# A change to a kernel

A Trainium2 kernel in raw Bass. Each change is traced through the code before it is run; then its result is given, and at the end why.

## The inputs

From the reference program:

~~~python
D_MODEL = 1024
BATCH = 1
SEQ = 512
DEPTH = 1
DEC_BATCH = 8
DEC_SEQ = 4
PAST_LEN = 4096
PAGE_SIZE = 128
H_A = 4
DV_A = D_MODEL // H_A
DK_A = DV_A // 2
CHUNK = 64
F_BIAS_LO = 3.0
F_BIAS_HI = 6.0
V_DIM = 128
H_B = D_MODEL // V_DIM
NOPE_DIM = 128
ROPE_DIM = 64
Q_LORA = 256
KV_LORA = 128
ROPE_THETA = 10000.0
Q_BLOCK = 128
SM_SCALE = (NOPE_DIM + ROPE_DIM) ** -0.5
D_FF = 2816
EPS = 1e-6
POOL_NUM = 5
POOL_DEN = 4
IN_SPLITS = (H_A * DK_A, H_A * DK_A, H_A * DV_A, H_A, H_A, H_A * DV_A, Q_LORA, KV_LORA, ROPE_DIM, D_MODEL, D_MODEL)
IN_COLS = 2 * H_A * DK_A + 2 * H_A * DV_A + 2 * H_A + Q_LORA + KV_LORA + ROPE_DIM + 2 * D_MODEL
kernel_name = "mlstm_mla_macaron_sandwich_step"
~~~

The reference program's inputs, by name, type and shape:

~~~text
x_prompt: float32 [1, 512, 1024]
x_sample: float32 [8, 4, 1024]
cache_kv_latent: float32 [1, 320, 128, 128]
cache_k_rope: float32 [1, 320, 128, 64]
state_mlstm_C: float32 [1, 8, 4, 256, 128]
state_mlstm_n: float32 [1, 8, 4, 128]
state_mlstm_m: float32 [1, 8, 4]
page_table: int32 [8, 32]
norm_ffn1_pre: float32 [1, 1024]
norm_ffn1_post: float32 [1, 1024]
w_ffn1_gu: float32 [1, 1024, 5632]
w_ffn1_down: float32 [1, 2816, 1024]
norm_mix_pre: float32 [1, 1024]
norm_mix_post: float32 [1, 1024]
w_in: float32 [1, 1024, 5576]
b_gates: float32 [1, 8]
w_uq: float32 [1, 256, 1536]
norm_q_lat: float32 [1, 256]
norm_kv_lat: float32 [1, 128]
w_uk: float32 [1, 128, 8, 128]
w_uv: float32 [1, 128, 8, 128]
norm_mlstm_h: float32 [1, 1024]
w_out: float32 [1, 1024, 1024]
norm_ffn2_pre: float32 [1, 1024]
norm_ffn2_post: float32 [1, 1024]
w_ffn2_gu: float32 [1, 1024, 5632]
w_ffn2_down: float32 [1, 2816, 1024]
~~~

## The kernel

This version passes the check below. Parts that the changes do not touch are left out, as marked.

~~~python
from contextlib import ExitStack
import concourse.bass as bass
from concourse import mybir
F32 = mybir.dt.float32
F32R = mybir.dt.float32r
I32 = mybir.dt.int32
ACT = mybir.ActivationFunctionType
ALU = mybir.AluOpType
AX = mybir.AxisListType
P = 128
D = 1024
KD = D // P
SEQ = 512
NB, TS = 8, 4
NS = NB * TS
T = SEQ + NS
# ... lines 17 to 20 left out
HB = 8
ROPE = 64
# ... lines 23 to 33 left out
SBUF_START, SBUF_END = 16512, 229344
UNIT = 11 * P
# ... lines 36 to 51 left out
K_ID, K_PERM, K_MT, K_MQ, K_COS, K_SIN, K_BM, K_SMQ, K_SEL, K_SMT, K_OH = (
# ... lines 53 to 88 left out
class Ring:
    def __init__(self, banks):
        self.banks, self.n, self.at = banks, 0, {}
# ... lines 92 to 101 left out
    def bank(self, name):
        return self.banks[self.at[name][0] % 2]
# ... lines 104 to 106 left out
    def filled(self, name, trip=0):
        return self.index(name, trip) + 1
    def taken(self, name, trip=0):
        return self.index(name, trip) + 1
def layer(nc, xT, w_gu1, w_dn1, w_in, w_out, w_gu2, w_dn2, w_pair, w_uv, vecs_d, consts_d, c0, m0_d, pages_d,
# ... lines 112 to 115 left out
    with ExitStack() as ctx:
        def sem(name):
            return ctx.enter_context(nc.semaphore(name))
        cursor = [SBUF_START]
        def size(shape):
            n = 4
            for s in shape[1:]:
                n *= s
            return (n + 31) // 32 * 32
        def at(name, shape, where, dt=F32):
            assert where + size(shape) <= SBUF_END, (name, where + size(shape) - SBUF_END)
            return nc.alloc_sbuf_tensor_at(name, shape, dt, offset=where)
        def put(name, shape, dt=F32):
            t = at(name, shape, cursor[0], dt)
            cursor[0] += size(shape)
            return t
        RAW_AT = cursor[0]
        raw = put("w_raw", [P, 2, UNIT])
        raw_r, raw_f = at("w_raw_r", [P, 2 * UNIT], RAW_AT, F32R), at("w_raw_f", [P, 2 * UNIT], RAW_AT)
        W_HI_AT = cursor[0]
        whi = put("w_hi", [P, 2, UNIT], F32R)
        W_LO_AT = cursor[0]
        wlo = put("w_lo", [P, 2, UNIT], F32R)
        w_pair1 = [at(f"w_pair1{i}", [P, 2 * QW], b + size([P, UNIT])) for i, b in enumerate((W_HI_AT, W_LO_AT))]
        GT_AT = cursor[0]
        gt = put("gt", [P, 2, T])
        SG_AT = cursor[0]
        sg = put("sg", [P, 2, T])
# ... lines 144 to 150 stand in the diff
        rt = put("rt", [P, T])
        rpre = put("rpre", [P, T])
        s2_lo = at("s2_lo", [P, QW], cursor[0], F32R)
        rpost = put("rpost", [P, T])
        s1_lo = at("s1_lo", [P, QW], cursor[0], F32R)
        tmp = put("tmp", [P, T])
# ... lines 157 to 160 left out
        X_AT = cursor[0]
        xhi = put("x_hi", [P, KD, T], F32R)
        XL_AT = cursor[0]
        xlo = put("x_lo", [P, KD, T], F32R)
        y_ffn = at("y_ffn", [P, KD, T], XL_AT)
        pair_w = at("pair_w", [P, 7, 2, QW], X_AT, F32R)
        pair_s = at("pair_s", [P, 3, QW], X_AT + size([P, 14 * QW]))
        assert X_AT + size([P, 17 * QW]) <= cursor[0]
        Z_AT = cursor[0]
# ... lines 170 to 178 left out
        W4LO_AT = cursor[0]
        w4lo = [at("w4_lo0", [P, KD // 2 * P], RT_AT, F32R), put("w4_lo1", [P, KD // 2 * P], F32R)]
        cursor[0] = Z_AT
        pg = [put("pg0", [P, 4, 4, PGW]), put("pg1", [P, 4, 4, PGW])]
        PG_END = cursor[0]
# ... lines 184 to 186 left out
        OL_AT = cursor[0]
        olat = put("olat", [P, HB, T])
        W_AT = cursor[0]
# ... lines 190 to 192 left out
        wp_odd = at("wp_odd", [P, 1024], cursor[0])
        probT = put("probT", [P, 2, SEQ])
        CQ_AT = cursor[0]
        cqlo = at("cq_lo", [P, 2, T], cursor[0], F32R)
# ... lines 197 to 207 stand in the diff
        ptab = put("ptab", [1, NB * NPG], I32)
        sst = put("sst", [P, 32])
# ... lines 210 to 212 left out
        OA_AT = cursor[0]
        o_acc = put("o_acc", [P, P])
        o_fin = put("o_fin", [P, P])
        qxs = at("qxs", [P, 3 * NS], OA_AT)
        rs1 = at("rs1", [P, NS], OA_AT + size([P, P]))
        rs2 = at("rs2", [P, NS], OA_AT + size([P, P]) + size([P, NS]))
        cursor[0] = OL_AT
        rowt = put("rowt", [4, 6, T])
        ifraw = put("ifraw", [4, 2, T])
        cursor[0] = W_AT
        rows = put("rows", [P, T])
        ckvraw = put("ckvraw", [P, T])
# ... lines 225 to 231 stand in the diff
        pt = put("pt", [P, NT, SEQ])
        hn = put("hn", [P, NT + 1, DV])
        st = put("st", [P, NB * 257])
        assert cursor[0] <= PG_END
        cursor[0] = W_AT
# ... lines 237 to 246 left out
        wuv = put("wuv", [P, HB * P])
        assert cursor[0] <= CQ_AT
        cursor[0] = CQ_AT
# ... lines 250 to 268 left out
        A = Ring([ctx.enter_context(nc.psum_tensor(f"bank_a{i}", [P, 512], F32)) for i in range(2)])
# ... lines 270 to 303 left out
        a_ready, a_read = sem("a_ready"), sem("a_read")
# ... lines 305 to 312 left out
        vchain, achain, pchain = sem("vchain"), sem("achain"), sem("pchain")
# ... lines 314 to 317 left out
        head0_landed = sem("head0_landed")
        hl_clear, hl_high, hl_split = sem("hl_clear"), sem("hl_high"), sem("hl_split")
# ... lines 320 to 326 stand in the diff
            sem("rtok_scaled"), sem("nmd_ready"), sem("e_ready"), sem("qpad_ready"), sem("akb_ready"))
        ss_ready, rs_ready, hs_ready = sem("ss_ready"), sem("rs_ready"), sem("hs_ready")
        st_landed, st_out = sem("st_landed"), sem("st_out")
        small_out = sem("small_out")
# ... lines 331 to 343 stand in the diff
            sem("sum_made"), sem("form_made"), sem("pair_hi"), sem("pair_split"), sem("pair_used"))
        first_kept, part_taken, gate_done = sem("first_kept"), sem("part_taken"), sem("gate_done")
# ... lines 346 to 353 left out
        cos, sin = consts[:, K_COS:K_COS + T], consts[:, K_SIN:K_SIN + T]
# ... lines 355 to 371 left out
        SQ_ADDED = dict(f1pre=0, f1post=8, mpre=14, mpost=26, f2pre=32, f2post=44)
# ... lines 373 to 377 left out
        def f32(ap):
            return ap.bitcast(F32)
# ... lines 380 to 470 left out
        HI_FIRST = [A11, A12, A22, S1, S2, S4, S3]
# ... lines 472 to 490 left out
        def _(sp):
# ... lines 492 to 542 left out
            def weight_stage(name, start=0):
# ... lines 544 to 557 left out
                lo = 1 if start else 0
# ... lines 559 to 580 left out
            def dense(n):
                for _ in range(n):
                    next(feed, None)
# ... lines 584 to 588 left out
            sp.dma_start(wp[:], w_pair[0]).then_inc(pair_landed[0], 16)
# ... lines 590 to 607 left out
            for p in range(HB // 2):
                dense(18)
                if p < 3:
                    sp.wait_ge(a_ready, A.filled(f"qls{p}"))
# ... lines 612 to 621 stand in the diff
            sp.dma_start(pm_out, sml[0:4, 49:50]).then_inc(small_out, 16)
            sp.dma_start(sm_out, sml[0:4, 56:64]).then_inc(small_out, 16)
# ... lines 624 to 633 left out
            for p in range(HB // 2):
                if p == 0:
                    dense(12)
                if p + 1 < HB // 2:
                    sp.wait_ge(a_ready, A.filled(f"ql{p}1"))
                    sp.dma_start(wp[:], w_pair[p + 1]).then_inc(pair_landed[0], 16)
# ... lines 640 to 652 left out
            sp.wait_ge(v_read, V.taken(f"o{HB - 1}"))
# ... lines 654 to 685 left out
            sp.dma_start(pC_out, pC[:]).then_inc(small_out, 16)
# ... lines 687 to 692 left out
                sp.dma_start(yT[:, 4 * j:4 * j + 4, HALF[0]], x[:, 4 * j:4 * j + 4, HALF[0]]).then_inc(x_out, 16)
            for j in range(4):
# ... lines 695 to 701 stand in the diff
                if A.earlier(name, trip) is not None:
                    pe.wait_ge(a_read, A.earlier(name, trip))
                return A.bank(name)
# ... lines 705 to 708 left out
            def unit(U, slot, G, pair, hi, lo, tiles, first, last, ready=None, ready_at=0):
# ... lines 710 to 712 left out
                for n, k in enumerate(tiles):
                    if ready is not None:
                        pe.wait_ge(ready, ready_at + n + 1)
                    for term, (w, v) in enumerate(((whi, hi), (whi, lo), (wlo, hi))):
# ... lines 717 to 760 left out
            def first_three(name, norm):
# ... lines 762 to 771 left out
                def step(j, s):
                    k, cols = steps[s]
                    hi, lo = tile_of(j, k)
# ... lines 775 to 1009 left out
            def dense(n):
                for _ in range(n):
                    next(feed, None)
# ... lines 1013 to 1029 left out
            pe.wait_ge(lat_ready, 1)
            blocks(bank_a("ct"), tiles_of(ckvT)).then_inc(a_ready, 1)
            nc.tensor.transpose(bank_a("cts")[0:NS, 0:P], ckvT[:, SEQ:T], ident).then_inc(a_ready, 1)
            dense(24)
            pe.wait_ge(cq_ready, 2)
            for p in range(HB // 2):
# ... lines 1036 to 1047 left out
                b = bank_a(f"qls{p}")
# ... lines 1049 to 1055 left out
            blocks(bank_a("rw"), tiles_of(rows)).then_inc(a_ready, 1)
            four_times(bank_a("rws"), rows[:, SEQ:T]).then_inc(a_ready, 1)
            dense(48)
            def query(p, m):
                pe.wait_ge(wp_split, p + 1)
# ... lines 1061 to 1075 stand in the diff
                if p < HB // 2:
                    if h % 2 and late:
                        latent_queries(p)
                    else:
                        query(p, 2 * (h % 2) + late)
            def two_scores(h, i):
# ... lines 1082 to 1098 stand in the diff
                    .then_inc(a_ready, 1)
            def values(h, i):
# ... lines 1101 to 1167 left out
            pe.wait_ge(a_read, A.taken(f"qls{HB // 2 - 1}"))
            pe.wait_ge(qs_done, HB // 2)
# ... lines 1170 to 1175 left out
            for p in range(HB // 2):
                if p % 2 == 0:
                    sample_new(PER * (p // 2))
                for h in (2 * p, 2 * p + 1):
# ... lines 1180 to 1189 left out
                    next_query(h, 0)
# ... lines 1191 to 1197 left out
                    turn(h, 3)
                    values(h, 2)
# ... lines 1200 to 1208 stand in the diff
            def head_first(h):
                if h:
# ... lines 1211 to 1214 left out
                nc.tensor.matmul(bank_a(f"bm{h}")[:, 0:SEQ], sel_hl[:, h, :], rows_hl[:],
                                 start=True, stop=True).then_inc(a_ready, 1)
                b = bank_a(f"bs{h}")
                nc.tensor.matmul(b[:, 0:NS], sel[:, h, :], rows2[0:4, SEQ:T], start=True, stop=True)
                nc.tensor.matmul(b[:, NS:72], sel[:, h, :], sml[0:4, 0:40], start=True, stop=True).then_inc(a_ready, 1)
            def head_keys(h):
                k = qk[:, h % 2, 1, :]
                blocks(bank_a(f"kt{h}"), tiles_of(k)).then_inc(a_ready, 1)
                four_times(bank_a(f"kts{h}"), k[:, SEQ:T]).then_inc(a_ready, 1)
# ... lines 1224 to 1272 left out
            def head_out(h):
# ... lines 1274 to 1278 left out
                blocks(bank_a(f"hs{h}"), [hn[:, NT, a * P:(a + 1) * P] for a in range(2)]).then_inc(a_ready, 1)
# ... lines 1280 to 1308 left out
            pe.wait_ge(v_read, V.taken(f"o{HB - 1}"))
# ... lines 1310 to 1383 left out
        def _(act):
            own = [0]
            def link(ins):
                own[0] += 1
                ins.then_inc(achain, 1)
                act.wait_ge(achain, own[0])
# ... lines 1390 to 1448 left out
            def inverse_half(name, out, width, a):
                act.wait_ge(a_ready, A.filled(f"{name}{a}"))
# ... lines 1451 to 1453 left out
            def inverse_root(name, out, width):
                for a in range(2):
                    act.wait_ge(a_ready, A.filled(f"{name}{a}"))
# ... lines 1457 to 1487 left out
            def pair_weight_hi(s, n):
                hi, _ = pair_weight(s, n)
# ... lines 1490 to 1607 left out
            def down(name, norm):
                u0, q = STAGE[name][0], DN_STAGE[name]
                def form_hi(n):
                    hi, _, raw_ = h_form(n)
# ... lines 1612 to 1615 left out
                    nc.scalar.activation(hi, raw_, ACT.Copy).then_inc(hf_hi, 1)
# ... lines 1617 to 1694 left out
            def take_values(h, a):
                act.wait_ge(vt_ready, 2 * h + a + 1)
                if h >= 2:
                    act.wait_ge(a_ready, A.filled(f"hs{h - 2}"))
# ... lines 1699 to 1714 left out
            def dense(n):
                for _ in range(n):
                    next(feed, None)
# ... lines 1718 to 1721 left out
            for n, src in enumerate((ckvraw[:], cq[:, 0, :], cq[:, 1, :])):
                nc.scalar.activation(lsq[:, n, :], src, ACT.Square).then_inc(lat_sq, 1)
            dense(24)
            for name, out, width in (("lat", rt, P), ("latq", rpost, 2 * P)):
                inverse_root(name, out, width)
            dense(24)
            act.wait_ge(row_abs, 1)
            link(nc.scalar.activation(rowt[:, 1, :], rowt[:, 1, :], ACT.Exp, scale=-1.0))
# ... lines 1730 to 1736 stand in the diff
            act.wait_ge(a_ready, A.filled("cts"))
            nc.scalar.activation(ckvtok[0:NS, NT, :], A.bank("cts")[0:NS, 0:P], ACT.Copy).then_inc(a_read, 1)
            act.wait_ge(cq_ready, 2)
            nc.scalar.activation(cqhi[:, :, 0:SEQ], cq[:, :, 0:SEQ], ACT.Copy).then_inc(cq_hi, 1)
            dense(24)
            for p in range(HB // 2):
                act.wait_ge(a_ready, A.filled(f"qs{p}"))
# ... lines 1744 to 1747 left out
                act.wait_ge(a_ready, A.filled(f"qls{p}"))
# ... lines 1749 to 1758 left out
            for i, at_col in ((0, 50), (1, 48)):
                half = slice(i * SEQ // 2, (i + 1) * SEQ // 2)
# ... lines 1761 to 1764 left out
            act.wait_ge(a_ready, A.filled("rw"))
            nc.scalar.activation(rtok[:, 0:NT, :], A.bank("rw")[:].rearrange("p (i n) -> p i n", i=NT)[:, :, 0:96],
                                 ACT.Copy).then_inc(a_read, 1)
            act.wait_ge(a_ready, A.filled("rws"))
            nc.scalar.activation(rtok[:, NT, :], A.bank("rws")[:, 0:96], ACT.Copy).then_inc(a_read, 1)
            def split_pair(p):
# ... lines 1771 to 1789 stand in the diff
                    if h % 2 and late:
# ... lines 1791 to 1796 stand in the diff
                act.wait_ge(a_ready, A.filled(f"sc{h}{i}"))
                nc.scalar.activation(piece(i), A.bank(f"sc{h}{i}")[:, 0:(i + 1) * P], ACT.Copy).then_inc(a_read, 1)
            def expo(h, i):
                act.wait_ge(mx_ready, 4 * h + i + 1)
                nc.scalar.activation(piece(i), piece(i), ACT.Exp, scale=SM,
                                     bias=sst[:, 4 + i:5 + i], accum_out=sst[:, 8 + i:9 + i]).then_inc(ex_ready, 1)
            def turned(h, i):
                act.wait_ge(a_ready, A.filled(f"tr{h}{i}"))
# ... lines 1805 to 1818 left out
            def sample_turned(m):
# ... lines 1820 to 1823 left out
                    nc.scalar.activation(probT[0:NS, m % 2, 0:P], o_bank[0:NS, 0:P], ACT.Copy).then_inc(turn_read, 1)
                else:
# ... lines 1826 to 1831 stand in the diff
            for m in range(3):
                query(0, m)
# ... lines 1834 to 1836 left out
            for p in range(HB // 2):
                if p % 2 == 0:
                    sample_new(PER * (p // 2))
                for h in (2 * p, 2 * p + 1):
# ... lines 1841 to 1850 left out
                    if h == HB - 1:
# ... lines 1852 to 1854 left out
                        nc.scalar.activation(rows_hl[0:4, :], rows2[0:4, 0:SEQ], ACT.Copy).then_inc(hl_high, 1)
                    if h % 2 == 0 and p + 1 < HB // 2:
# ... lines 1857 to 1862 left out
                    next_query(h, 0)
                    dense(13)
                    turned(h, 2)
                    sample_exp(m1)
# ... lines 1867 to 1875 stand in the diff
                if h:
                    act.wait_ge(a_read, A.taken(f"hs{h - 1}"))
                nc.scalar.activation(nmb[:], A.bank(f"bm{h}")[:], ACT.Copy).then_inc(a_read, 1)
                act.wait_ge(a_ready, A.filled(f"bs{h}"))
                if h:
                    act.wait_ge(a_read, A.taken(f"u{h - 1}{NB - 1}"))
                nc.scalar.activation(smp[:], A.bank(f"bs{h}")[:, 0:72], ACT.Copy).then_inc(a_read, 1)
            def head_keys(h):
                act.wait_ge(a_ready, A.filled(f"kt{h}"))
# ... lines 1885 to 1892 left out
                act.wait_ge(a_ready, A.filled(f"kts{h}"))
# ... lines 1894 to 1961 left out
            for m in range(KD):
                if m != 1:
                    next_unit("out", m // 4, m % 4 if m else 1, n)
                if m == 0:
                    act.wait_ge(a_ready, A.filled(f"u{HA - 1}{NB - 1}"))
# ... lines 1967 to 1989 left out
        def _(dve):
            own = [0]
            def link(ins):
                own[0] += 1
                ins.then_inc(vchain, 1)
                dve.wait_ge(vchain, own[0])
            def loop_link(trip, per, k, ins):
                ins.then_inc(vchain, 1)
                dve.wait_ge(vchain, trip * per + (own[0] + k))
            def lo_part(U, slot, tiles):
                dve.wait_ge(w_hi, U + 1)
                nc.vector.tensor_tensor(wlo[:, slot, 0:tiles * P], raw[:, slot, 0:tiles * P],
                                        f32(whi[:, slot, 0:tiles * P]), ALU.subtract).then_inc(w_split, 1)
            def lo_of_first(name, j):
# ... lines 2004 to 2010 left out
                hi, out = (w3hi[:], w3lo[:]) if j == 0 else (whi[:, j - 2, 0:KD * P], wlo[:, j - 2, 0:KD * P])
                nc.vector.tensor_tensor(out, raw[:, j % 2, 0:KD * P], f32(hi), ALU.subtract).then_inc(w_split, 1)
            def take_raw(name, n):
                dve.wait_ge(w_used, STAGE[name][0] + 1)
                nc.vector.tensor_copy(halves(tmp[:]), acc[0 if name == "in" else 1][:, :, 0:HT]).then_inc(raw_read, 1)
# ... lines 2016 to 2029 left out
            def add_half(norm, m, a):
                first, n_ = BY_HALF[norm]
                n, at_ = SQ_ADDED[norm] + m, first + n_ * a + m - KD + n_
                dve.wait_ge(half_squared, at_ + 1)
                dve.wait_ge(sq_added, SQ_ADDED[norm] + KD - n_)
                if at_ > first:
                    dve.wait_ge(half_added, at_)
                nc.vector.tensor_tensor(accq[:, HALF[a]], accq[:, HALF[a]], sq[:, n % 2, HALF[a]], ALU.add)\
                    .then_inc(half_added, 1)
            def norm_in(norm, gain, fresh=None):
                name = dict(f1pre="gu1", mpre="in", f2pre="gu2")[norm]
                steps = STEPS[norm]
                def add_step(s):
                    k, cols = steps[s]
                    dve.wait_ge(vchain, own[0])
                    nc.vector.tensor_tensor(x[:, k, cols], x[:, k, cols], tmp[:, cols], ALU.add).then_inc(x_new, 1)
                if norm == "f2pre":
                    lo_of_first(name, 1)
                for s in range(len(steps) + 1):
                    new = s < len(steps) and fresh is not None
                    if new:
# ... lines 2051 to 2058 left out
                        nc.vector.tensor_tensor(tmp[:, cols], y[:, k, cols], rpost[:, cols], ALU.mult).then_inc(vchain, 1)
# ... lines 2060 to 2063 left out
                    if s:
# ... lines 2065 to 2067 left out
                        nc.vector.scalar_tensor_tensor(out=xlo[:, k, cols], in0=x[:, k, cols],
                                                       scalar=vecs[:, gain + k:gain + k + 1], in1=f32(xhi[:, k, cols]),
                                                       op0=ALU.mult, op1=ALU.subtract).then_inc(x_split, 1)
# ... lines 2071 to 2089 left out
            def pair_lo_part(name, s, n):
                g = NP * GU_STAGE[name] + s
                hi, lo = pair_weight(s, n)
                dve.wait_ge(pair_hi, 7 * g + n + 1)
                nc.vector.tensor_tensor(lo, pair_form(s, n), f32(hi), ALU.subtract).then_inc(pair_split, 1)
            def pair_sum(name, s, n):
# ... lines 2096 to 2108 left out
                else:
                    if s >= 2:
                        dve.wait_ge(pair_split, 7 * (g - 1) + S3 + 1)
                    nc.vector.tensor_tensor(pair_form(s, S3), a11, a21, ALU.subtract).then_inc(sum_made, 1)
            def pair_difference(name, s, n):
                g = NP * GU_STAGE[name] + s
                a11, a12, _, _ = pair_halves(s)
                if n == S2:
# ... lines 2117 to 2120 left out
                    nc.vector.tensor_tensor(pair_form(s, S2), pair_form(s, S1), a11, ALU.subtract).then_inc(form_made, 1)
                else:
                    dve.wait_ge(sum_made, 2 * g + 2)
                    dve.wait_ge(form_made, 2 * g + 1)
                    nc.vector.tensor_tensor(pair_form(s, S4), a12, pair_form(s, S2), ALU.subtract).then_inc(form_made, 1)
            def split_h_lo(q, i):
                k = DIRECT[i]
                dve.wait_ge(h_hi_done, KC * q + i + 1)
                nc.vector.tensor_tensor(hlo[:, k, :], hid[:, k, :], f32(hhi[:, k, :]), ALU.subtract).then_inc(h_ready, 1)
            def x_forms(q, gain):
# ... lines 2131 to 2139 left out
                nc.vector.tensor_tensor(xf_raw[:, 4, :, :], b12, b11, ALU.subtract).then_inc(x_summed, 1)
                yield
                nc.vector.tensor_tensor(xf_raw[:, 6, :, :], b22, b12, ALU.subtract).then_inc(x_summed, 1)
                yield
                dve.wait_ge(x_summed, 2 * q + 1)
                nc.vector.tensor_tensor(xf_raw[:, 2, :, :], b22, xf_raw[:, 4, :, :], ALU.subtract).then_inc(x_formed, 1)
                yield
                dve.wait_ge(x_formed, 2 * q + 1)
                nc.vector.tensor_tensor(xf_raw[:, 10, :, :], b21, xf_raw[:, 2, :, :], ALU.subtract).then_inc(x_formed, 1)
# ... lines 2149 to 2161 left out
            def gate_up(name, norm, gain):
# ... lines 2163 to 2207 left out
                nc.vector.tensor_tensor(tmp[:], tmp[:], rpre[:], ALU.mult).then_inc(acc_read, 1)
# ... lines 2209 to 2284 left out
            def down(name, norm):
# ... lines 2286 to 2291 left out
                def form(i):
# ... lines 2293 to 2298 left out
                    nc.vector.tensor_tensor(out, a, b, ALU.subtract).then_inc(hf_made, 1)
                def form_lo(n):
                    hi, lo, raw_ = h_form(n)
                    dve.wait_ge(hf_made, 4 * (q + 1))
                    dve.wait_ge(hf_hi, 7 * q + [A11, S1, S2, A12, S4, S3, A22].index(n) + 1)
                    nc.vector.tensor_tensor(lo, raw_, f32(hi), ALU.subtract).then_inc(hf_split, 1)
# ... lines 2305 to 2313 left out
                def block_lo_part(p, n):
                    g = 4 * q + p
                    at_ = (HI_FIRST if p else [A11, A12, A22, S1, S2, S4, S3]).index(n)
                    dve.wait_ge(dn_made, 4 * g + 4)
                    dve.wait_ge(dn_hi, 7 * g + at_ + 1)
# ... lines 2319 to 2458 left out
            def dense(n):
                for _ in range(n):
                    next(feed, None)
# ... lines 2462 to 2466 left out
            nc.vector.tensor_tensor(cq[:, 0, :], tmp[:], rpre[:], ALU.mult).then_inc(d_read, 2)
# ... lines 2468 to 2478 left out
            nc.vector.memset(qrope_s[ROPE:P, 0, :, :], 0.0).then_inc(qrope_clear, 1)
# ... lines 2480 to 2482 left out
            nc.vector.scalar_tensor_tensor(out=ckvT[:], in0=ckvraw[:], scalar=vecs[:, V_CKV:V_CKV + 1], in1=rt[:],
                                           op0=ALU.mult, op1=ALU.mult).then_inc(lat_ready, 1)
# ... lines 2485 to 2488 left out
            for k in range(2):
                nc.vector.scalar_tensor_tensor(out=cq[:, k, :], in0=cq[:, k, :], scalar=vecs[:, V_CQ + k:V_CQ + k + 1],
                                               in1=rpost[:], op0=ALU.mult, op1=ALU.mult).then_inc(cq_ready, 1)
            dve.wait_ge(c_landed, 32)
            dve.wait_ge(d_read, 4)
            for b in range(2):
                mine, other = slice(b * ROPE // 2, (b + 1) * ROPE // 2), slice((1 - b) * ROPE // 2, (2 - b) * ROPE // 2)
                nc.vector.tensor_tensor(tmp[other, :], kraw[mine, :], sin[mine, :], ALU.mult)
            link(nc.vector.tensor_tensor(krT[0:ROPE, :], kraw[0:ROPE, :], cos[0:ROPE, :], ALU.mult))
            nc.vector.tensor_tensor(krT[0:ROPE, :], krT[0:ROPE, :], tmp[0:ROPE, :], ALU.subtract).then_inc(kr_half, 2)
# ... lines 2499 to 2507 left out
            bs, lfs = by_req(bb[:, SEQ:T]), by_req(lf[:, SEQ:T])
# ... lines 2509 to 2515 left out
            for p in range(HB // 2):
                dense(18)
                dve.wait_ge(v_ready, V.filled(f"rots{p}"))
                if p:
                    dve.wait_ge(qs_done, p)
                nc.vector.tensor_tensor(rs1[:], V.bank(f"rots{p}")[:, 0:NS], sin[:, SEQ:T], ALU.mult).then_inc(v_read, 1)
# ... lines 2522 to 2543 left out
            nc.vector.tensor_tensor(bs, cs, ms[:, :, TS - 1:TS].to_broadcast([4, NB, TS]), ALU.subtract)
            nc.vector.tensor_tensor(by_req(lf[:, 0:NS]), m0.to_broadcast([4, NB, TS]), ms, ALU.subtract)
            nc.vector.tensor_tensor(lf[:, NS:NS + NB].rearrange("p (b t) -> p b t", t=1), m0, ms[:, :, TS - 1:TS],
                                    ALU.subtract).then_inc(row_sums, 1)
            dve.wait_ge(cq_hi, 1)
            dve.wait_ge(a_ready, A.filled(f"qs{HB // 2 - 1}"))
            nc.vector.tensor_tensor(cqlo[:, :, 0:SEQ], cq[:, :, 0:SEQ], f32(cqhi[:, :, 0:SEQ]), ALU.subtract)\
# ... lines 2551 to 2556 left out
            def split_pair(p):
# ... lines 2558 to 2575 stand in the diff
                dve.wait_ge(a_read, A.taken(f"sc{h}{i}"))
                d = piece(i)[:, i * P:(i + 1) * P]
                link(nc.vector.tensor_tensor(d, d, mask_qk, ALU.add))
                link(nc.vector.reduce_max(sst[:, i:i + 1], piece(i), AX.X))
                nc.vector.tensor_scalar(sst[:, 4 + i:5 + i], sst[:, i:i + 1], -SM, None, ALU.mult).then_inc(mx_ready, 1)
            def normalise(h, i):
                dve.wait_ge(ex_ready, 4 * h + i + 1)
                link(nc.vector.reciprocal(sst[:, 12 + i:13 + i], sst[:, 8 + i:9 + i]))
                nc.vector.tensor_scalar(piece(i), piece(i), sst[:, 12 + i:13 + i], None, ALU.mult).then_inc(pr_ready, 1)
            def take_output(h):
                dve.wait_ge(v_ready, V.filled(f"o{h}"))
                nc.vector.tensor_copy(olat[:, h, 0:SEQ], V.bank(f"o{h}")[:]).then_inc(v_read, 1)
# ... lines 2588 to 2602 left out
            def sample_sum(m):
# ... lines 2604 to 2619 left out
                if m % PER == PER - 1:
                    dve.wait_ge(l_ready, m - g)
                    link(nc.vector.reciprocal(sm_inv[:, g:g + 1], sm_l[:, m:m + 1]))
                    dve.wait_ge(o_read, o_filled(m))
                    nc.vector.tensor_scalar(o_fin[:], o_acc[:], sm_inv[:, g:g + 1], None, ALU.mult).then_inc(of_ready, 1)
            def sample_finish(g):
                dve.wait_ge(o_ready, o_filled(PER * g + PER - 1) + 1)
                b = SEQ + 4 * TS * g
                nc.vector.tensor_copy(olat[:, :, b:b + 4 * TS].rearrange("p h (j t) -> p j h t", j=4),
                                      o_bank[:, 0:P].rearrange("p (j h t) -> p j h t", j=4, h=HB)).then_inc(o_read, 1)
            def sample_new(m):
                sample_highest(m)
# ... lines 2632 to 2641 stand in the diff
                    sample_new(PER * (p // 2))
                for h in (2 * p, 2 * p + 1):
# ... lines 2644 to 2647 left out
                    if h == HB - 1:
                        dve.wait_ge(a_ready, A.filled(f"q{HB // 2 - 1}2"))
# ... lines 2650 to 2655 left out
                    if h % 2 == 0 and p + 1 < HB // 2:
# ... lines 2657 to 2661 left out
                    sample_sum(m0)
                    sample_highest(m1)
# ... lines 2664 to 2677 stand in the diff
            def head_first(h):
                dve.wait_ge(a_read, A.taken(f"bm{h}"))
# ... lines 2680 to 2683 left out
                dve.wait_ge(a_read, A.taken(f"bs{h}"))
# ... lines 2685 to 2687 left out
                link(nc.vector.tensor_tensor(qi[:], qk[:, h % 2, 0, SEQ:T], smp[:, NS:2 * NS], ALU.mult))
                nc.vector.tensor_tensor(qpad[:], own_req, qi[:].rearrange("p (o t) -> p o t", o=1)
                                        .to_broadcast([P, NB, NS]), ALU.mult).then_inc(qpad_ready, 1)
            def head_weights(h, j):
                dve.wait_ge(e_ready, 6 * h + j + 1)
                if j < NT:
                    dve.wait_ge(v_ready, V.filled(f"s{h}{j}"))
# ... lines 2695 to 2698 left out
                else:
                    dve.wait_ge(v_ready, V.filled(f"ss{h}"))
# ... lines 2701 to 2707 left out
            def take_middle(h):
                dve.wait_ge(v_ready, V.filled(f"cm{h}"))
# ... lines 2710 to 2723 left out
            def head_divide(h, i):
# ... lines 2725 to 2727 left out
                dve.wait_ge(v_ready, V.filled(name))
# ... lines 2729 to 2736 left out
            def head_update(h, r_):
                s = st[:, r_ * 257:(r_ + 1) * 257]
                ring, ready, read = (A, a_ready, a_read) if r_ % 4 >= 2 else (V, v_ready, v_read)
                dve.wait_ge(ready, ring.filled(f"u{h}{r_}"))
# ... lines 2741 to 2748 left out
            def head_out(h):
                g = gl1[:, h % 2, :, :]
                dve.wait_ge(g1_landed[h % 2], 16 * (h // 2 + 1))
                for a in range(2):
# ... lines 2753 to 2755 left out
                    dve.wait_ge(v_ready, V.filled(f"h{h}{a}"))
# ... lines 2757 to 2762 left out
                dve.wait_ge(a_ready, A.filled(f"hs{h}"))
                for a in range(2):
                    k = 2 * h + a
                    for i in range(2):
                        at_ = a * P + 16 * i
# ... lines 2768 to 2774 left out
            def outputs(k):
# ... lines 2776 to 2781 left out
                for a in range(2):
                    h_ = slice(a * HT, (a + 1) * HT)
                    dve.wait_ge(v_ready, V.filled(f"y{k}{a}"))
# ... lines 2785 to 2791 left out
            def split_merged(k):
                dve.wait_ge(xhi_done, X_SPLIT["out"] + k + 1)
                nc.vector.tensor_tensor(xlo[:, k, :], olat[:, k, :], f32(xhi[:, k, :]), ALU.subtract).then_inc(x_split, 1)
            for h in range(HA):
# ... lines 2796 to 2824 left out
                dve.wait_ge(v_ready, V.filled(f"pc{h}"))
# ... lines 2826 to 2938 left out
def constants():
# ... lines 2940 to 2953 left out
    own = np.repeat(np.eye(NB, dtype=np.float32), TS, axis=1)
# ... lines 2955 to 2964 left out
def kernel(**inputs):
# ... lines 2966 to 2991 left out
    for at, name, n in ((V_F1PRE, "norm_ffn1_pre", 8), (V_F1POST, "norm_ffn1_post", 8), (V_MPRE, "norm_mix_pre", 8),
                        (V_MPOST, "norm_mix_post", 8), (V_F2PRE, "norm_ffn2_pre", 8),
                        (V_F2POST, "norm_ffn2_post", 8), (V_HN, "norm_mlstm_h", 8), (V_CQ, "norm_q_lat", 2),
                        (V_CKV, "norm_kv_lat", 1)):
# ... lines 2996 to 3017 left out
    for name, v in feeds:
        v = np.ascontiguousarray(v)
        arrays[f"in_{name}"] = v
        args.append(nc.dram_tensor(f"in_{name}", v.shape, mybir.dt.from_np(v.dtype), kind="ExternalInput").ap())
    for name, shape in outs:
        args.append(nc.dram_tensor(f"out_{name}", shape, F32, kind="ExternalOutput").ap())
# ... lines 3024 to 3033 left out
~~~

## The check

Each version is built for the chip and then run in the instruction-level simulator with its race detector on. The run must end, and the outputs must be finite and agree with the reference within bounds. A version can fail by a data race, a semaphore race, a deadlock, NaN or inf, wrong values, a read of memory that it has not written, or a refusal by the build. The simulator fills memory that was never written with NaN and refuses most reads of bytes that still belong to an earlier tile.

## Change 1, to the kernel above

~~~diff
--- before.py
+++ after.py
@@ -144,7 +144,10 @@
         w3hi, w3lo = at("w3_hi", [P, KD * P], SG_AT, F32R), at("w3_lo", [P, KD * P], GT_AT, F32R)
         SQ_AT = cursor[0]
         sq = put("sq", [P, 2, T])
-        wphi, cqhi = at("wp_hi", [P, 768], SG_AT, F32R), at("cq_hi", [P, 2, T], SQ_AT, F32R)
+        wp_hole = at("wp_hi", [P, 2, UNIT], W_HI_AT, F32R)
+        wphi = wp_hole[:, :, KD * P:UNIT]
+        cqhi = at("cq_hi", [P, 2, T], SQ_AT, F32R)
+        kvhi, krhi = (at(n, [P, SEQ], SG_AT + i * size([P, T]), F32R) for i, n in enumerate(("kv_hi", "kr_hi")))
         w_pair0 = at("w_pair0", [P, 2, 2 * QW], SQ_AT)
         accq = put("accq", [P, T])
         RT_AT = cursor[0]
@@ -197,11 +200,15 @@
         cq = put("cq", [P, 2, T])
         wplo = at("wp_lo", [P, 768], cursor[0], F32R)
         wp = put("wp", [P, 1024])
-        qn = put("qn", [P, 2, SEQ])
-        ql = put("ql", [P, 2, SEQ])
+        qn_at = [cursor[0], cursor[0] + size([P, 2, SEQ])]
+        qn = [at(f"qn{i}", [P, SEQ], qn_at[1 - i]) for i in range(2)]
+        qlhi = put("ql_hi", [P, 2, SEQ], F32R)
+        qllo = put("ql_lo", [P, 2, SEQ], F32R)
+        kvlo = at("kv_lo", [P, T], cursor[0], F32R)
         ckvT = put("ckvT", [P, T])
+        krlo = at("kr_lo", [P, T], cursor[0], F32R)
         krT = put("krT", [P, T])
-        qr_turned = put("qr_turned", [P, SEQ])
+        q_rope = [at("q_rope0", [P, SEQ], RT_AT, F32R), put("q_rope1", [P, SEQ], F32R)]
         ckvtok = put("ckvtok", [P, NT + 1, P])
         qlat_s = put("qlat_s", [P, NB, HT_T])
         qrope_s = put("qrope_s", [P, 2, NB, HT_T])
@@ -225,7 +232,7 @@
         kraw = put("kraw", [P, T])
         lsq = put("lsq", [P, 3, T])
         assert cursor[0] <= W_AT + size([P, 10 * P]) + 2 * size([P, 2, SEQ])
-        qrx, qr, rows2 = accq, rt, rpost
+        qrx, rows2 = accq, rpost
         cursor[0] = Z_AT
         qk = put("qk", [P, 2, 2, T])
         vtok = put("vtok", [P, 2, NT + 1, 257])
@@ -320,7 +327,7 @@
         cq_hi, cq_split, wp_hi, wp_split = sem("cq_hi"), sem("cq_split"), sem("wp_hi"), sem("wp_split")
         vt_ready, vt_read = sem("vt_ready"), sem("vt_read")
         lat_sq, lat_ready, cq_ready = sem("lat_sq"), sem("lat_ready"), sem("cq_ready")
-        kr_half, kr_ready = sem("kr_half"), sem("kr_ready")
+        kr_half = sem("kr_half")
         rows_clear, vtok_ones, qrope_clear = sem("rows_clear"), sem("vtok_ones"), sem("qrope_clear")
         row_abs, row_log, row_sums, row_exp = sem("row_abs"), sem("row_log"), sem("row_sums"), sem("row_exp")
         rtok_scaled, nmd_ready, e_ready, qpad_ready, akb_ready = (
@@ -331,13 +338,15 @@
         g1_landed, g2_landed, merged = ([sem(f"g1_landed{i}") for i in range(2)], [sem(f"g2_landed{i}") for i in range(2)],
                                         sem("merged"))
         pair_landed, qr_ready, qs_done = [sem(f"pair_landed{i}") for i in range(2)], sem("qr_ready"), sem("qs_done")
-        mx_ready, ex_ready, inv_ready, pr_ready = sem("mx_ready"), sem("ex_ready"), sem("inv_ready"), sem("pr_ready")
+        mx_ready, ex_ready, pr_ready = sem("mx_ready"), sem("ex_ready"), sem("pr_ready")
         ptab_landed, ptab_bounded, wuv_landed = sem("ptab_landed"), sem("ptab_bounded"), sem("wuv_landed")
         key_landed, lat_landed = ([[sem(f"{w}_landed{b}{q}") for q in range(4)] for b in range(2)] for w in ("key", "lat"))
         pg_used = sem("pg_used")
         s_ready, s_read, turn_ready, turn_read, o_ready, o_read = (
             sem("s_ready"), sem("s_read"), sem("turn_ready"), sem("turn_read"), sem("o_ready"), sem("o_read"))
         q_mid_ready, mid_ready = sem("q_mid_ready"), sem("mid_ready")
+        lat_out, keys_hi, kv_split = sem("lat_out"), sem("keys_hi"), sem("kv_split")
+        ql_hi_done, qr_rotated, qr_hi_done = sem("ql_hi_done"), sem("qr_rotated"), sem("qr_hi_done")
         sn_ready, l_ready, of_ready = sem("sn_ready"), sem("l_ready"), sem("of_ready")
         pair_raw = [sem(f"pair_raw{i}") for i in range(2)]
         sum_made, form_made, pair_hi, pair_split, pair_used = (
@@ -612,10 +621,10 @@
                     sp.dma_start((wp_odd if p % 2 else wp)[:], w_pair[(p + 2) % 4]).then_inc(pair_landed[p % 2], 16)
                 key_pages(sp, 1, p)
                 if p == 0:
-                    sp.wait_ge(kr_ready, 1)
+                    sp.wait_ge(kr_half, 2)
                     sp.wait_ge(lat_ready, 1)
-                    sp.dma_start(ckv_out, ckvT[:]).then_inc(small_out, 16)
-                    sp.dma_start(kr_out, krT[0:ROPE, :]).then_inc(small_out, 16)
+                    sp.dma_start(ckv_out, ckvT[:]).then_inc(lat_out, 16)
+                    sp.dma_start(kr_out, krT[0:ROPE, :]).then_inc(lat_out, 16)
                 dense(18)
             dense(24)
             sp.wait_ge(row_sums, 1)
@@ -695,7 +704,8 @@
                 sp.wait_ge(x_new, X_NEW["y"] + j + 1)
                 sp.dma_start(yT[:, 2 * j:2 * j + 2, HALF[1]], x[:, 2 * j:2 * j + 2, HALF[1]]).then_inc(x_out, 16)
             sp.wait_ge(x_out, 16 * 6)
-            sp.wait_ge(small_out, 16 * 5)
+            sp.wait_ge(small_out, 16 * 3)
+            sp.wait_ge(lat_out, 16 * 2)
         @block.tensor
         def _(pe):
             def bank_a(name, trip=0):
@@ -1061,15 +1071,15 @@
                 pe.wait_ge(cq_split, 1)
                 b = bank_a(f"q{p}{m}")
                 for k in range(2):
-                    at_ = slice(k * 384 + m * P, k * 384 + (m + 1) * P)
-                    for term, (w, v) in enumerate(((wphi, cqhi), (wphi, cqlo), (wplo, cqhi))):
-                        ins = nc.tensor.matmul(b[:], w[:, at_], v[:, k, 0:SEQ],
+                    hi, lo = wphi[:, k, m * P:(m + 1) * P], wplo[:, k * 384 + m * P:k * 384 + (m + 1) * P]
+                    for term, (w, v) in enumerate(((hi, cqhi), (hi, cqlo), (lo, cqhi))):
+                        ins = nc.tensor.matmul(b[:], w, v[:, k, 0:SEQ],
                                                start=k == 0 and term == 0, stop=k == 1 and term == 2)
                 ins.then_inc(a_ready, 1)
             def latent_queries(p):
                 pe.wait_ge(a_read, A.taken(f"q{p}2"))
                 for e in range(2):
-                    nc.tensor.matmul(bank_a(f"ql{p}{e}")[:], wp[:, 768 + e * P:768 + (e + 1) * P], qn[:, e, :],
+                    nc.tensor.matmul(bank_a(f"ql{p}{e}")[:], wp[:, 768 + e * P:768 + (e + 1) * P], qn[e][:],
                                      start=True, stop=True).then_inc(a_ready, 1)
             def next_query(h, late):
                 p = h // 2 + 1
@@ -1082,17 +1092,14 @@
                 if i == 0:
                     pe.wait_ge(a_read, A.taken(f"ql{h // 2}1"))
                     pe.wait_ge(qr_ready, h // 2 + 1)
-                    pe.wait_ge(kr_ready, 1)
-                bs = []
+                    pe.wait_ge(kv_split, 1)
+                hi, lo, rope = qlhi[:, h % 2, :], qllo[:, h % 2, :], q_rope[h % 2]
                 for c in (i, i + 1):
-                    n = (c + 1) * P
+                    q, n = slice(c * P, (c + 1) * P), (c + 1) * P
                     b = bank_a(f"sc{h}{c}")
-                    nc.tensor.matmul(b[:, 0:n], ql[:, h % 2, c * P:n], ckvT[:, 0:n], start=True, stop=False)
-                    bs.append((c, n, b))
-                for c, n, b in bs:
-                    g = slice(ROPE, P) if (h + c) % 2 else slice(0, ROPE)
-                    nc.tensor.matmul(b[:, 0:n], (qr_turned if c % 2 else qr)[g, c * P:n], krT[g, 0:n],
-                                     start=False, stop=True).then_inc(a_ready, 1)
+                    for term, (w, v) in enumerate(((hi, kvhi), (hi, kvlo), (lo, kvhi), (rope, krhi), (rope, krlo))):
+                        ins = nc.tensor.matmul(b[:, 0:n], w[:, q], v[:, 0:n], start=term == 0, stop=term == 4)
+                    ins.then_inc(a_ready, 1)
             def turn(h, i):
                 pe.wait_ge(pr_ready, 4 * h + i + 1)
                 blocks(bank_a(f"tr{h}{i}"), [pr[:, PR_AT[i] + j * P:PR_AT[i] + (j + 1) * P] for j in range(i + 1)])\
@@ -1200,9 +1207,13 @@
                     dense(18)
                     sample_turn(m1)
                     values(h, 3)
-                    dense(13)
-                    next_query(h, 1)
-                    dense(13)
+                    if h % 2:
+                        next_query(h, 1)
+                        dense(26)
+                    else:
+                        dense(13)
+                        next_query(h, 1)
+                        dense(13)
                     sample_values(m1)
             dense(16)
             sample_finish(1)
@@ -1730,7 +1741,10 @@
             nc.scalar.activation(rowt[:, 1, :], rowt[:, 1, :], ACT.Ln, bias=1.0).then_inc(row_log, 1)
             dense(48)
             act.wait_ge(kr_half, 2)
-            nc.scalar.activation(krT[ROPE:P, 0:SEQ], krT[0:ROPE, 0:SEQ], ACT.Copy).then_inc(kr_ready, 1)
+            nc.scalar.activation(krhi[0:ROPE, :], krT[0:ROPE, 0:SEQ], ACT.Copy)
+            nc.scalar.activation(krhi[ROPE:P, :], krT[0:ROPE, 0:SEQ], ACT.Copy).then_inc(keys_hi, 1)
+            act.wait_ge(lat_ready, 1)
+            nc.scalar.activation(kvhi[:], ckvT[:, 0:SEQ], ACT.Copy).then_inc(keys_hi, 1)
             act.wait_ge(a_ready, A.filled("ct"))
             nc.scalar.activation(ckvtok[:, 0:NT, :], A.bank("ct")[:].rearrange("p (i n) -> p i n", i=NT), ACT.Copy)\
                 .then_inc(a_read, 1)
@@ -1771,19 +1785,19 @@
                 act.wait_ge(pair_landed[0], 16 * (3 + p))
                 if p:
                     act.wait_ge(a_ready, A.filled(f"q{p - 1}2"))
-                nc.scalar.activation(wphi[:], wp[:, 0:768], ACT.Copy).then_inc(wp_hi, 1)
+                nc.scalar.activation(wphi, wp[:, 0:768].rearrange("p (k n) -> p k n", k=2), ACT.Copy).then_inc(wp_hi, 1)
             split_pair(0)
             dense(48)
             def query(p, m):
                 act.wait_ge(a_ready, A.filled(f"q{p}{m}"))
                 if m == 2 and p:
                     act.wait_ge(qr_ready, p)
-                out = qrx[:, 0:SEQ] if m == 2 else qn[:, m, :]
+                out = qrx[:, 0:SEQ] if m == 2 else qn[m][:]
                 nc.scalar.activation(out, A.bank(f"q{p}{m}")[:], ACT.Copy).then_inc(a_read, 1)
             def latent_queries(p):
+                act.wait_ge(a_ready, A.filled(f"ql{p}1"))
                 for e in range(2):
-                    act.wait_ge(a_ready, A.filled(f"ql{p}{e}"))
-                    nc.scalar.activation(ql[:, e, :], A.bank(f"ql{p}{e}")[:], ACT.Copy).then_inc(a_read, 1)
+                    nc.scalar.activation(qlhi[:, e, :], A.bank(f"ql{p}{e}")[:], ACT.Copy).then_inc(ql_hi_done, 1)
             def next_query(h, late):
                 p = h // 2 + 1
                 if p < HB // 2:
@@ -1791,6 +1805,10 @@
                         latent_queries(p)
                     else:
                         query(p, 2 * (h % 2) + late)
+            def rope_high(p):
+                act.wait_ge(qr_rotated, p + 1)
+                nc.scalar.activation(q_rope[0][0:ROPE, :], qrx[0:ROPE, 0:SEQ], ACT.Copy)
+                nc.scalar.activation(q_rope[1][ROPE:P, :], qrx[ROPE:P, 0:SEQ], ACT.Copy).then_inc(qr_hi_done, 1)
             def piece(i):
                 return pr[:, PR_AT[i]:PR_AT[i] + (i + 1) * P]
             def take(h, i):
@@ -1826,6 +1844,8 @@
                     nc.scalar.activation(probT[:, m % 2, :], o_bank, ACT.Copy).then_inc(turn_read, 1)
             def sample_new(m):
                 sample_exp(m)
+                if m == 0:
+                    rope_high(0)
                 dense(12)
                 sample_turned(m)
                 dense(6)
@@ -1867,9 +1887,16 @@
                     turned(h, 3)
                     dense(18)
                     sample_turned(m1)
-                    dense(13)
-                    next_query(h, 1)
-                    dense(13)
+                    if h % 2:
+                        next_query(h, 1)
+                        dense(4)
+                        if h < HB - 1:
+                            rope_high(h // 2 + 1)
+                        dense(22)
+                    else:
+                        dense(13)
+                        next_query(h, 1)
+                        dense(13)
             dense(16)
             def head_first(h):
                 act.wait_ge(a_ready, A.filled(f"bm{h}"))
@@ -2558,18 +2585,39 @@
                 dve.wait_ge(wp_hi, p + 1)
                 nc.vector.tensor_tensor(wplo[:], wp[:, 0:768], f32(wphi[:]), ALU.subtract).then_inc(wp_split, 1)
             split_pair(0)
+            def split_keys():
+                dve.wait_ge(lat_out, 32)
+                dve.wait_ge(a_ready, A.filled("cts"))
+                dve.wait_ge(keys_hi, 2)
+                low = slice(0, ROPE)
+                nc.vector.tensor_tensor(krlo[ROPE:P, 0:SEQ], krT[low, 0:SEQ], f32(krhi[low, :]), ALU.subtract)
+                nc.vector.tensor_tensor(krlo[low, 0:SEQ], krT[low, 0:SEQ], f32(krhi[low, :]), ALU.subtract)
+                nc.vector.tensor_tensor(kvlo[:, 0:SEQ], ckvT[:, 0:SEQ], f32(kvhi[:]), ALU.subtract).then_inc(kv_split, 1)
+            split_keys()
             dense(48)
             def turn_rope(p):
                 dve.wait_ge(a_read, A.taken(f"q{p}2"))
                 for b in range(4):
                     mine, other = slice(32 * b, 32 * b + 32), slice(32 * (b ^ 1), 32 * (b ^ 1) + 32)
-                    nc.vector.tensor_tensor(tmp[other, 0:SEQ], qrx[mine, 0:SEQ], sin[mine, 0:SEQ], ALU.mult)
+                    ins = nc.vector.tensor_tensor(tmp[other, 0:SEQ], qrx[mine, 0:SEQ], sin[mine, 0:SEQ], ALU.mult)
+                own[0] += 1
+                ins.then_inc(vchain, 1)
             def rotate(p):
-                link(nc.vector.tensor_tensor(qr[:, 0:SEQ], qrx[:, 0:SEQ], cos[:, 0:SEQ], ALU.mult))
+                q = qrx[:, 0:SEQ]
+                dve.wait_ge(vchain, own[0])
+                link(nc.vector.tensor_tensor(q, q, cos[:, 0:SEQ], ALU.mult))
+                nc.vector.tensor_tensor(q, q, tmp[:, 0:SEQ], ALU.subtract).then_inc(qr_rotated, 1)
+            def rope_low(p):
+                dve.wait_ge(qr_hi_done, p + 1)
                 low, high = slice(0, ROPE), slice(ROPE, P)
-                nc.vector.tensor_tensor(qr_turned[high, :], qr[low, 0:SEQ], tmp[low, 0:SEQ], ALU.subtract)
-                link(nc.vector.tensor_tensor(qr_turned[low, :], qr[high, 0:SEQ], tmp[high, 0:SEQ], ALU.subtract))
-                nc.vector.tensor_tensor(qr[:, 0:SEQ], qr[:, 0:SEQ], tmp[:, 0:SEQ], ALU.subtract).then_inc(qr_ready, 1)
+                nc.vector.tensor_tensor(q_rope[0][high, :], qrx[low, 0:SEQ], f32(q_rope[0][low, :]), ALU.subtract)
+                nc.vector.tensor_tensor(q_rope[1][low, :], qrx[high, 0:SEQ], f32(q_rope[1][high, :]), ALU.subtract)\
+                    .then_inc(qr_ready, 1)
+            def latent_low(p):
+                for e in range(2):
+                    dve.wait_ge(ql_hi_done, 2 * p + e + 1)
+                    nc.vector.tensor_tensor(qllo[:, e, :], A.bank(f"ql{p}{e}")[:], f32(qlhi[:, e, :]), ALU.subtract)\
+                        .then_inc(a_read, 1)
             def piece(i):
                 return pr[:, PR_AT[i]:PR_AT[i] + (i + 1) * P]
             def highest(h, i):
@@ -2632,10 +2680,12 @@
                 if m:
                     sample_finish(0)
                 else:
-                    rotate(0)
+                    rope_low(0)
                 dense(18)
                 sample_sum(m)
             turn_rope(0)
+            rotate(0)
+            latent_low(0)
             dense(12)
             for p in range(HB // 2):
                 if p % 2 == 0:
@@ -2664,14 +2714,20 @@
                     if h % 2 and p + 1 < HB // 2:
                         turn_rope(p + 1)
                     dense(18)
-                    take_output(h)
                     if h % 2 and p + 1 < HB // 2:
                         rotate(p + 1)
+                    take_output(h)
                     if h == HB - 1:
                         dve.wait_ge(hl_high, 1)
                         nc.vector.tensor_tensor(rows_hl[32:36, :], rows2[0:4, 0:SEQ], f32(rows_hl[0:4, :]), ALU.subtract)\
                             .then_inc(hl_split, 1)
-                    dense(26)
+                    if h % 2 and p + 1 < HB // 2:
+                        dense(4)
+                        latent_low(p + 1)
+                        rope_low(p + 1)
+                        dense(22)
+                    else:
+                        dense(26)
                     sample_sum(m1)
             dense(16)
             sample_finish(1)
~~~

### Trace

**Step 1. The hunks, in order.**
- SBUF: `wphi` becomes a view of the tails of both `w_hi` slots, columns 1024:1408, shape [P, 2, 384]. `kvhi` and `krhi` take `SG_AT`.
- SBUF: `qn` becomes two tiles laid over `qlhi`/`qllo`. `kvlo` lies on `ckvT`, `krlo` on `krT`. `q_rope[0]` is at `RT_AT`, and `q_rope[1]` replaces `qr_turned`.
- `qr` goes, as `qrx` is now rotated in place.
- Semaphores: `kr_ready` and `inv_ready` go. `lat_out`, `keys_hi`, `kv_split`, `ql_hi_done`, `qr_rotated` and `qr_hi_done` come.
- SP: the two latent stores count on `lat_out`; `small_out` ends at 48.
- PE: query slices, `qn[e]`, five-term scores, and a moved `next_query(h, 1)`.
- ACT: `krhi`, `kvhi`, `wphi`, `qlhi`, `rope_high`.
- DVE: `split_keys`, `turn_rope`, `rotate`, `rope_low`, `latent_low`.

**Step 2. Space and overlays.** The old `qn` + `ql` took 4096 + 4096 bytes and `qr_turned` 2048. The new `qlhi` + `qllo` take 8192 and `q_rope[1]` 2048, so the cursor does not move. `qn[0]` sits at offset 4096, over `qllo[:, 0, :]`; `qn[1]` sits at offset 0, over `qlhi[:, 0, :]`. `kvhi` fills 2048 of the 2176 bytes of its half of `sg`.

**Step 3. Does the query overlay destroy live data?** PE reads `qn[0]`, then `qn[1]`. ACT waits `A.filled(f"ql{p}1")` before either `qlhi` write, and the Trainium skill on TensorE says matmuls complete in program order, so both reads are done. DVE writes `qllo[:, 0, :]` only after `ql_hi_done` reaches 2p+1. For the next pair, `query(p+1, 0)` writes `qn[0]` during head 2p, after `q{p+1}0` is filled. If head 2p's scores precede that query on PE, they have read slot 0. Head 2p+1 reads slot 1 only. The placement of `two_scores` is left out, but `turned(h, 2)` right after `next_query(h, 0)` agrees with scores having come first.

**Step 4. `a_read` has two incrementing engines. Can an increment be mistaken?** `ql{p}0` and `ql{p}1` are entries n and n+1, both taken by DVE. Could ACT take entry n+2 before DVE takes n+1? The next printed A user is `two_scores(h, 0)`, which waits `A.taken(f"ql{h // 2}1")` before it writes. On the other side, ACT's earlier takes precede `ql_hi_done` on ACT's FIFO queue. The count keeps its order.

**Step 5. PSUM banks.** DVE reads the `ql{p}0` bank while ACT may read `ql{p}1`. Consecutive ring entries use different banks. DVE reads `ql{p}1` only after ACT's second `ql_hi_done`, so no bank is read by both at once. `latent_low` has one PSUM input, which is legal.

**Step 6. Keys split in place.** `split_keys` overwrites `ckvT[:, 0:SEQ]` and `krT[:, 0:SEQ]`. The stores are finished at `lat_out` 32, the transposes at `A.filled("cts")`, and ACT's copies at `keys_hi` 2. The sample columns SEQ:T stay intact. The first subtraction reads `krT[low]` into the upper half; the second overwrites `krT[low]`. Is that write-after-read safe with no wait? VectorE is FIFO, and the skill's stale-data warning concerns a read after a write. It also says the next op starts once the pipe is empty, so the earlier read is over. All input pairs start at the same quadrant (0/0 or 64/64), so the hang clause does not apply.

**Step 7. `kvhi` on `SG_AT`.** `w3hi` also lies there. ACT writes `krhi` after `kr_half` 2 and `kvhi` after `lat_ready` too. Both come from projection results, which PE produces after its first units. The exact units are left out.

**Step 8. `wphi` in the weight tails.** Units of 8 tiles end at column 1024. The printed `lo_part` writes `0:tiles * P`. `w_pair1` starts at slot 1's column 0 and belongs to the gate stages. PE's slice `wphi[:, k, m * P:(m + 1) * P]` covers 0:384 of each slot and matches `wplo`'s k·384 + m·128.

**Step 9. A shape that was not rewritten.** `tensor_tensor(wplo[:], wp[:, 0:768], f32(wphi[:]), ...)` mixes [P, 768] with [P, 2, 384]. Each has 768 elements per partition in the same order, and each operand carries its own step/count pairs, so values and hardware encoding agree. Other lines shape operands alike, such as the `t=1` rearrange on `lf` and the new rearrange in ACT's copy. Whether the builder compares shapes exactly is not printed, and the Trainium skill does not say. This is the main open risk.

**Step 10. Rope values and order.** The upper half of `q_rope[0]` holds the low part of the lower-half query, while `krhi` and `krlo` repeat the same key in both halves. The two terms therefore sum (hi+lo)·krhi + (hi+lo)·krlo. `q_rope[1]` mirrors this for odd heads. `rotate` waits `vchain` for `turn_rope`, then links before subtracting. ACT reads after `qr_rotated`; ACT's next `qrx` write waits `qr_ready` p, given by `rope_low(p-1)`.

**Step 11. Deadlock.** At the start, DVE runs `turn_rope(0)`, `rotate(0)`, `latent_low(0)`, then `sample_new(0)`. ACT's `rope_high(0)` follows `sample_exp(0)`, and `rope_low(0)` comes after `sample_highest(0)`, so it blocks nothing that ACT needs. In odd heads ACT runs `next_query`, 4 dense steps, `rope_high`; DVE runs 4 dense steps, `latent_low`, `rope_low`. The dense totals stay 26. `lat_out` depends only on `kr_half` and `lat_ready`, both earlier on DVE. The last pair skips all of it by `h < HB - 1` and `p + 1 < HB // 2`. Final counts are 3 on `small_out` (pm, sm, pC) and 2 on `lat_out`.

**Step 12. Weighing.** No ordering fault was found. The riskiest new access is the overwriting of `ckvT` by `kvlo`, closed by the three waits in `split_keys`. The mixed-rank subtraction of step 9 could be refused at build, but no printed line shows such a rule. A pass is forecast with moderate confidence, a build refusal being the main alternative.

Verdict before the run: it passes the check (chance of passing: 62 in 100).

### Result

The version passed the check. It also gave the right result on a Trainium2 chip.

## Why change 1 passed

A near version failed with a data race:

~~~text
RaceCondition: Single-core race (core 0)
WRITE(accq_66) without proper synchronization with prior op READ(accq_66) which is DVE instruction #636, but this WRITE is only synchronized with DVE instructions through #629.
Prior Instruction I-18532 : DVE TensorTensor wait:S[a_read]>=25 out=[dt.float32@tmp_72_set+17408:[[544, 32], [1, 512]]] in=[dt.float32@accq_66_set:[[544, 32], [1, 512]], dt.float32@consts_94_set+1056:[[2472, 32], [1, 512]]] op=AluOpType.mult 
[cut]
~~~

From that version to this one:

~~~diff
--- before.py
+++ after.py
@@ -2600,7 +2600,10 @@
                 for b in range(4):
                     mine, other = slice(32 * b, 32 * b + 32), slice(32 * (b ^ 1), 32 * (b ^ 1) + 32)
-                    nc.vector.tensor_tensor(tmp[other, 0:SEQ], qrx[mine, 0:SEQ], sin[mine, 0:SEQ], ALU.mult)
+                    ins = nc.vector.tensor_tensor(tmp[other, 0:SEQ], qrx[mine, 0:SEQ], sin[mine, 0:SEQ], ALU.mult)
+                own[0] += 1
+                ins.then_inc(vchain, 1)
             def rotate(p):
                 q = qrx[:, 0:SEQ]
+                dve.wait_ge(vchain, own[0])
                 link(nc.vector.tensor_tensor(q, q, cos[:, 0:SEQ], ALU.mult))
                 nc.vector.tensor_tensor(q, q, tmp[:, 0:SEQ], ALU.subtract).then_inc(qr_rotated, 1)
~~~

The easiest place to break is the query rotation, which now runs in place. `turn_rope` reads `qrx` four times, each as `qrx[mine, 0:SEQ]`, and `rotate` then overwrites it with `tensor_tensor(q, q, cos[:, 0:SEQ], ALU.mult)`. `qrx` is `accq`. The old `rotate` wrote `qr` instead, and its later write to `qr` came after a `link`, so nothing overwrote `qrx` here.

In this version `turn_rope` increments `vchain` on its fourth multiply, counts it in `own[0]`, and `rotate` does `dve.wait_ge(vchain, own[0])` before the write.

The near version lacked exactly those lines. Its message reports an unsynchronized WRITE of `accq_66` against the READ by DVE instruction #636. That read starts at partition 0 and its output in `tmp` at 17408 = 32 × 544, partition 32, so it is the b = 0 multiply. The write was synchronized only through #629. The message does not print the write; it is likely `rotate`'s first multiply.

The deciding rule comes from the message and the repair together: here a later write on the same engine needed a wait after the read. The `link` inside `rotate` follows the offending write, so it cannot protect that read. Whether the near version would go wrong on a chip was not run.

The trace in hindsight. Step 10 decided it: "`rotate` waits `vchain` for `turn_rope`" is the closing line, though the step never says that the danger is the in-place write over `qrx`, and step 12 ranks `ckvT` higher.

Step 6, "All input pairs start at the same quadrant (0/0 or 64/64)", is right that no pair crosses quadrants, but its 64/64 fits no pair of `split_keys`: all three are 0/0. Also in step 6, "the next op starts once the pipe is empty" is too wide: the VectorE page says an op that is not held starts earlier. By that page's model the second subtraction is held, its output moving from partition 64 to 0. Why the checker accepts that pair without a wait is not shown.

Step 11's "`lat_out` depends only on `kr_half` and `lat_ready`" is too narrow: on SP the two stores also stand behind `sp.wait_ge(a_ready, A.filled(f"qls{p}"))` for p = 0.

Steps 3 and 7 rested partly on left-out lines. The result settles step 9's shape doubt: the build accepted it.

To carry over. When a separate output is folded into its input buffer, list the earlier reads of that buffer, same-engine ones included, and find the wait or explicit drain standing before the first overwrite; the `krT` pair of `split_keys` was accepted without one. A `link` after the overwrite does not serve.
